# A change to a kernel

A Trainium2 kernel in raw Bass. Each change is traced through the code before it is run; then its result is given, and at the end why.

## The inputs

From the reference program:

~~~python
D_MODEL = 1024
BATCH = 1
SEQ = 512
DEPTH = 1
CTX_LEN = 256
GRID_W = 64
N_HEADS = 16
N_KV_HEADS = 4
GROUP = N_HEADS // N_KV_HEADS
HEAD_DIM = D_MODEL // N_HEADS
ATTN_WIDTH = N_HEADS * HEAD_DIM
KV_WIDTH = N_KV_HEADS * HEAD_DIM
WINDOW = 128
Q_BLOCK = 128
ROPE_BASE = 10000.0
CONV_WIDTH = D_MODEL
CONV_SIZE = 3
N_EXPERTS = 16
EXPERT_FF = D_MODEL
CAPACITY_FACTOR = 2
N_MOD = 6
IN_WIDTH = ATTN_WIDTH + 2 * KV_WIDTH + 3 * CONV_WIDTH + 2 * D_MODEL
EPS = 1e-6
NEG_INF = -1e30
GMLP_WIDTH = 768
GMLP_GROUPS = 4
GMLP_GROUP_DIM = GMLP_WIDTH // GMLP_GROUPS
GMLP_CHUNK = 128
HEAD_DIM_2 = 64
HEADS_PER_GROUP = 4
DILATED_GROUPS = ((128, 1), (512, 4), (2048, 16))
N_ATTN_GROUPS = 3
N_ATTN_HEADS = N_ATTN_GROUPS * HEADS_PER_GROUP
ATTN_WIDTH_2 = N_ATTN_HEADS * HEAD_DIM_2
ATTN_OUT_WIDTH = HEADS_PER_GROUP * HEAD_DIM_2
ATTN_BLOCK = 128
ROPE_THETA = 500000.0
ROT_DIM = HEAD_DIM_2 // 4
N_BRANCHES = 2
D_FF = 2816
CONV_WIDTH_2 = 3
_drawn_inputs = setup_inputs
def setup_inputs(seed=0):
    out = dict(first_inputs(seed))
    for name, value in second_inputs(seed + 1).items():
        if name != "x":
            out[name + "_2"] = value
    return out
def setup_inputs(seed=0):
    import zlib
    import numpy as np
    out = dict(_drawn_inputs(seed))
    spreads = {}
    factors = {'ctx': 3.696,
     'norm1_g': 5.212,
     'attn_sink': 8.0,
     'norm2_g': 6.415,
     'mix_norm_g_2': 4.801,
     'gmlp_norm_g_2': 8.0,
     'ffn_norm_g_2': 11.121,
     'conv_b_2': 31.946,
     'final_norm_g_2': 8.07}
    for name, (base, spread) in spreads.items():
        noise = np.random.default_rng([zlib.crc32(name.encode()), seed]).standard_normal(out[name].shape)
        drawn = base * np.exp(spread * noise) if base else spread * noise
        out[name] = jnp.asarray(drawn.astype(out[name].dtype))
    for name, factor in factors.items():
        out[name] = (out[name] * factor).astype(out[name].dtype)
    return out
~~~

## The kernel

This version passes the check below. Parts that the changes do not touch are left out, as marked.

~~~python
from contextlib import ExitStack
import numpy as np
import concourse.bass as bass
from concourse import mybir
P = 128
T = 512
D = 1024
L = 256
NE = 16
CAP = 64
FF = 2816
F32 = mybir.dt.float32
# ... lines 13 to 17 left out
AX = mybir.AxisListType
TWO_PI_INV = 0.15915494309189535
MAGIC = 12582912.0
C_COS, C_SIN, C_IOTA, C_FREQ, C_SIGN, C_ID = 0, 512, 1024, 1088, 1089, 1090
C_END = C_ID + 128
M_PREV, M_NEXT, M_ID = 0, 128, 256
# ... lines 24 to 26 left out
def two_pi_parts():
    parts, rest = [], 2.0 * np.pi
    for shift in (9, 21, 33):
        p = np.floor(rest * 2.0**shift) / 2.0**shift
        parts.append(float(p))
        rest -= p
    parts.append(float(np.float32(rest)))
    return parts
class Queues:
    def __init__(self, nc, ctx):
# ... lines 37 to 39 left out
        self.sem = {k: ctx.enter_context(nc.semaphore(f"s_{k}")) for k in ("pe", "act", "dve", "pool")}
        self.count = {k: 0 for k in self.sem}
        self.seen = {k: {} for k in self.eng}
        self.ctx = ctx
        self.n_sems = 0
    def wait(self, e, tokens):
# ... lines 46 to 56 left out
    def op(self, e, fn, *tokens, inc=True):
        self.wait(e, tokens)
        if inc:
            self.count[e] += 1
            sem = self.sem[e]
            self.items[e].append(lambda: fn(self.eng[e]).then_inc(sem, 1))
            return (e, sem, self.count[e])
        self.items[e].append(lambda: fn(self.eng[e]))
        return None
    def new_sem(self, name):
        return [name, self.ctx.enter_context(self.nc.semaphore(name)), 0]
    def dma(self, e, out, in_, s, *tokens):
        self.wait(e, tokens)
# ... lines 70 to 78 left out
def build(nc, a, out):
    with ExitStack() as top:
        q = Queues(nc, top)
        sc = ExitStack()
        def sb(name, cols, dt=F32, stack=top, parts=P):
            return stack.enter_context(nc.sbuf_tensor(name, [parts, cols], dt))
        ps = top.enter_context(nc.psum_tensor("ps", [P, 8 * 512], F32))
        def bank(b, lo=0, hi=512):
            return ps[:, b * 512 + lo:b * 512 + hi]
        free = {b: None for b in range(8)}
        def mm(o, l, r, start, stop, *tokens, inc=False):
            return q.op("pe", lambda e: e.matmul(o, l, r, start=start, stop=stop, skip_group_check=True),
                        *tokens, inc=inc)
        def tr(o, i, ident, *tokens, inc=False):
            return q.op("pe", lambda e: e.transpose(o, i, ident), *tokens, inc=inc)
        def act(o, i, f, *tokens, bias=None, scale=None, accum=None):
            kw = {}
            if bias is not None:
                kw["bias"] = bias
            if scale is not None:
                kw["scale"] = scale
            if accum is not None:
                kw["accum_out"] = accum
            return q.op("act", lambda e: e.activation(o, i, f, **kw), *tokens)
        def tt(o, x, y, op, *tokens, e="dve"):
            return q.op(e, lambda g: g.tensor_tensor(o, x, y, op), *tokens)
        def ts(o, x, s1, s2, op0, op1, *tokens, e="dve"):
            return q.op(e, lambda g: g.tensor_scalar(o, x, s1, s2, op0, op1), *tokens)
        def ts1(o, x, s1, op0, *tokens, e="dve"):
            return q.op(e, lambda g: g.tensor_scalar(o, x, s1, None, op0), *tokens)
        def stt(o, x, s, y, op0, op1, *tokens):
            return q.op("dve", lambda g: g.scalar_tensor_tensor(o, x, s, y, op0, op1), *tokens)
        def cp(o, x, *tokens, e="dve"):
            return q.op(e, lambda g: g.tensor_copy(o, x), *tokens)
# ... lines 113 to 127 left out
        def slab(src, nk, cols, pool=None, after=None):
            use = pool or slots
            s = Slab(src, nk, cols, use[slab.n % len(use)], after)
            slab.n += 1
            last = slab.last.get(s.slot[1][0])
            s.prev = last
            slab.last[s.slot[1][0]] = s
            slabs.append(s)
            return s
        slab.n = 0
        slab.last = {}
        def rows(w, k0, nk, c0, nc_):
            return w[k0 * P:(k0 + nk) * P, c0:c0 + nc_].rearrange("(k p) n -> p k n", p=P)
        wsp = []
        wfree = [None, None]
        state = {"nsplit": 0}
        def prepare(s):
# ... lines 145 to 149 left out
            hi, lo = wsp[i]
# ... lines 151 to 161 left out
            s.split = (hi[:, 0:n].rearrange("p (k n) -> p k n", n=s.cols),
                       lo[:, 0:n].rearrange("p (k n) -> p k n", n=s.cols), t2, i)
        plan = []
        def ahead(s):
            prepare(s)
            k = plan.index(s)
            if k + 1 < len(plan) and slabs.index(plan[k + 1]) <= slabs.index(s) + 3:
                prepare(plan[k + 1])
        lb = {"banks": [0, 1], "n": 0}
        def next_bank():
            b = lb["banks"][lb["n"] % len(lb["banks"])]
            lb["n"] += 1
            return b
        late = []
        def flush():
            run = late[:]
            late.clear()
            for f in run:
                f()
        def lin_t(*args):
            for _ in lin_steps(*args):
                pass
        def lin_wide(s, hh, hl, N, evac, *tokens):
            ahead(s)
            nm = s.cols // P
            hi, lo, tok, i = s.split
            bs = [next_bank() for _ in range(nm)]
            done = []
            for k in range(s.nk):
                g = [t[k] if isinstance(t, dict) else t for t in tokens]
                for m in range(nm):
                    c, o = slice(m * P, (m + 1) * P), bank(bs[m], 0, N)
                    mm(o, hi[:, k, c], hh[:, k, 0:N], k == 0, False, free[bs[m]], tok, *g)
                    mm(o, hi[:, k, c], hl[:, k, 0:N], False, False)
                    t = mm(o, lo[:, k, c], hh[:, k, 0:N], False, k == s.nk - 1, inc=k == s.nk - 1)
                    done.append(t)
            wfree[i] = t
            flush()
            for m in range(nm):
                free[bs[m]] = evac(m, bank(bs[m], 0, N), done[m - nm])
        def lin_steps(parts, hh, hl, N, evac, *tokens):
            nm = parts[0].cols // P
            tot = sum(s.nk for s in parts)
            bs = [None] * nm
            if len(parts) > 1:
                bs = [next_bank() for _ in range(nm)]
            base = 0
            for n, s in enumerate(parts):
                ahead(s)
                hi, lo, tok, i = s.split
                for m in range(nm):
                    if bs[m] is None:
                        bs[m] = next_bank()
                    o = bank(bs[m], 0, N)
                    for k in range(s.nk):
                        first, last = base + k == 0, base + k == tot - 1
                        c = slice(m * P, (m + 1) * P)
                        w = (free[bs[m]], tok) if k == 0 else ()
                        g = [t[base + k] if isinstance(t, dict) else t for t in tokens]
                        mm(o, hi[:, k, c], hh[:, base + k, 0:N], first, False, *w, *g)
                        mm(o, hi[:, k, c], hl[:, base + k, 0:N], False, False)
                        t = mm(o, lo[:, k, c], hh[:, base + k, 0:N], False, last,
                               inc=last or (k == s.nk - 1 and m == nm - 1))
                    if m == nm - 1:
                        wfree[i] = t
                    flush()
                    if last:
# ... lines 229 to 234 stand in the diff
            for n, cols in enumerate(toks):
                b = next_bank()
                o = bank(b, 0, s.cols)
                for k in range(s.nk):
                    w = (free[b], tok) if k == 0 else ()
                    g = [t[k] if isinstance(t, dict) else t for t in tokens]
                    mm(o, hh[:, k, cols], hi[:, k, :], k == 0, False, *w, *g)
                    mm(o, hl[:, k, cols], hi[:, k, :], False, False)
                    t = mm(o, hh[:, k, cols], lo[:, k, :], False, k == s.nk - 1, inc=k == s.nk - 1)
                free[b] = evac(n, o, t)
            wfree[i] = t
        cst = sb("cst", C_END)
# ... lines 247 to 253 left out
        onesrow = sb("onesrow", 512)
# ... lines 255 to 265 left out
        X = sb("X", 4096)
        x_d = nc.dram_tensor("x_spill", (P, 4096), F32, kind="Internal").ap()
        s_sp = q.new_sem("s_sp")
        Xv = X[:, :].rearrange("p (c t) -> p c t", t=T)
# ... lines 270 to 278 left out
        ident = cst[:, C_ID:C_ID + 128]
        sc1 = ExitStack()
        wsp[:] = [[sb(f"wsp{i}{h}", 2048, F32R, sc1) for h in "hl"] for i in range(2)]
        H = sb("H", 8192, F32R, sc1)
        M = sb("M", 4096, F32, sc1)
        A = sb("A", 4096, F32, sc1)
        KR = sb("KR", 8192, F32R, sc1)
        V = sb("V", 1536, F32, sc1)
        tb2 = sb("tb2", 1024, F32, sc1)
        tbr = sb("tbr", 512, F32R, sc1)
        mk = sb("mk", M_END1, BF16, sc1)
        Hh = H[:, 0:4096].rearrange("p (c t) -> p c t", t=T)
        Hl = H[:, 4096:8192].rearrange("p (c t) -> p c t", t=T)
# ... lines 292 to 304 left out
        t_id = q.dma("act", ident, a["const_a"][:, C_ID:C_ID + 128], s_id)
        ctok = A[:, 2048:4096].rearrange("p (a d) -> p a d", d=D)
        xtok = M[:, :].rearrange("p (a d) -> p a d", d=D)
        t_ctx = q.dma("act", ctok, a["ctx"][0].rearrange("(a p) d -> p a d", p=P), s_ctx)
# ... lines 309 to 312 left out
        t_cst = q.dma("act", cst[:, 0:C_ID], a["const_a"][:, 0:C_ID], s_cst)
        t_sink = q.dma("act", sink[:, :],
                       a["attn_sink"].rearrange("o g j -> o (g j)").to_broadcast([P, 16]), s_snk)
        t_mask = q.dma("pool", mk[:, :], a["const_b"], s_mask)
        t_ones = q.op("pool", lambda e: e.memset(ones[:, :], 1.0 / D))
        t_eps = q.op("pool", lambda e: e.memset(epst[:, :], 1e-6))
        t_onesrow = q.op("pool", lambda e: e.memset(onesrow[:, :], 1.0))
        t = tr(bank(0, 0, 112), vrow[0:112, :], ident[0:112, 0:112], t_id, t_vec, inc=True)
        t_vt1 = cp(vt1[:, :], bank(0, 0, 112), t)
        free[0] = t_vt1
        bmod = vt1[:, 16:64]
# ... lines 324 to 328 left out
        modv = modT[:, :].rearrange("p (c w) -> p c w", w=2)
        def mod_slab(s, n):
            b = next_bank()
            for k in range(8):
                t = mm(ps[0:2, b * 512:b * 512 + 256], cTv[:, k, :], s.raw[:, k, :], k == 0, k == 7,
                       *((free[b], t_c, s.token) if k == 0 else ()), inc=k == 7)
            s.released = t
            t = cp(mrow[:, :], ps[0:2, b * 512:b * 512 + 256], t, state.get("mrow"))
            for h in range(2):
                t2 = tr(bank(b, 256 + 2 * h, 258 + 2 * h), mrow[:, h * P:(h + 1) * P], ident[0:2, 0:2], t,
                        inc=h == 1)
            state["mrow"] = t2
            for h in range(2):
                c = 2 * n + h
                t = ts1(modv[:, c, :], bank(b, 256 + 2 * h, 258 + 2 * h), bmod[:, c:c + 1], ALU.add, t2)
            free[b] = t
            return t
        def mod_late(s, n):
            i = n % 2
            o = acc2[:, i * 256:i * 256 + 256]
            t = ts1(o, s.raw[:, 0, :], cTv[:, 0, 0:1], ALU.mult, s.token, t_c, state.get(("acc2", i)))
            for k in range(1, 8):
                t = stt(o, s.raw[:, k, :], cTv[:, k, 0:1], o, ALU.mult, ALU.add, t)
# ... lines 352 to 363 stand in the diff
                b = next_bank()
                for i in range(ntile):
                    t = tr(bank(b, i * P, (i + 1) * P), src[:, i, c * P:(c + 1) * P], ident,
                           *((free[b], t_in, t_id) if i == 0 else ()), inc=i == ntile - 1)
                if c % 2:
                    t = cp(dst[:, c, :], bank(b, 0, ntile * P), t)
                else:
                    t = act(dst[:, c, :], bank(b, 0, ntile * P), ACT.Copy, t)
                t_dst[c] = free[b] = t
        class Norm:
            def __init__(self, b, acc, N=T, weights=None, bufs=None, e="dve", after=None):
                self.b, self.N, self.g, self.n, self.e = b, N, weights, 0, e
# ... lines 376 to 378 left out
                self.tok = {0: after, 1: after}
                self.sum = after
            def add(self, c, x, *tokens):
                i = self.n % 2
                o = self.acc if self.n == 0 else self.bufs[i][:, 0:self.N]
                sc_ = None if self.g is None else self.g[:, c:c + 1]
                t = act(o, x, ACT.Square, *tokens, self.sum if self.n == 0 else self.tok[i], scale=sc_)
                if self.n:
                    t = self.tok[i] = tt(self.acc, self.acc, o, ALU.add, t, self.sum, e=self.e)
                self.sum = t
                self.n += 1
            def mean(self):
                self.last = mm(bank(self.b, 0, self.N), ones[:, :], self.acc, True, True, self.sum, t_ones,
                               free[self.b], inc=True)
                return self.last
            def root(self, rs, mean=True):
                if mean:
                    self.mean()
                t = act(rs, bank(self.b, 0, self.N), ACT.Sqrt, self.last, t_eps, bias=epst[:, :])
# ... lines 398 to 400 left out
        def apply(norm, src, gA, evac, *tokens, dst=None):
            N = norm.N
            last = {0: norm.tok[0], 1: norm.tok[1]}
            for c in range(8):
                o = dst[:, c, :] if dst is not None else tb[:, (c % 2) * 512:(c % 2) * 512 + N]
                t = stt(o, src[:, c, 0:N], gA[:, c:c + 1], norm.rs, ALU.mult, ALU.mult, norm.done, *tokens,
                        last[c % 2])
                state["apply"] = t
                last[c % 2] = evac(c, o, t)
            state["tb"] = [last[0], last[1]]
        def split_to(hh, hl, done, gB=None, after=None):
            def f(c, o, t):
                N = o.shape[-1]
                if gB is not None:
                    t = act(o, o, ACT.Identity, t, bias=gB[:, c:c + 1])
                t1 = act(hh[:, c, 0:N], o, ACT.Copy, t, after)
                t2 = tt(hl[:, c, 0:N], o, hh[:, c, 0:N].bitcast(F32), ALU.subtract, t, t1, after, e="pool")
                done[c] = t2
                return t2
            return f
        w_mod, w_in = a["w_mod"][0], a["w_in"][0]
        s_mod = [slab(rows(w_mod, 0, 8, 256 * n, 256), 8, 256) for n in range(8)]
        def sp_slab(w, k0, nk, c0, ncols=256):
            s = slab(rows(w, k0, nk, c0, ncols), nk, ncols)
            plan.append(s)
# ... lines 426 to 442 stand in the diff
        ctxT = A[:, 0:2048].rearrange("p (c t) -> p c t", t=L)
        lb["banks"] = [0, 1, 2, 3]
        for n in range(2):
            mod_slab(s_mod[n], n)
        t_dst = {}
        to_t(ctok, 2, ctxT, t_ctx)
        t_ctxT = dict(t_dst)
        nctx = Norm(6, tb2[:, 0:L], L)
        for c in range(8):
            nctx.add(c, ctxT[:, c, :], t_ctxT[c])
            if c % 4 == 3:
                mod_slab(s_mod[2 + c // 4], 2 + c // 4)
        nctx.root(tb2[:, 0:L])
        state["tb"] = [nctx.tok[0], nctx.tok[1]]
        to_t(xtok, 4, Xv, t_x)
        t_xT = dict(t_dst)
        nx = Norm(7, tb[:, 1024:1536])
        for c in range(8):
            nx.add(c, Xv[:, c, :], t_xT[c])
# ... lines 462 to 464 left out
        state["tb"] = [nx.tok[0], nx.tok[1]]
        sh1, csh1 = modv[:, 0:8, 0], modv[:, 0:8, 1]
        t = stt(gA1[:, :], modv[:, 8:16, 0], 1.0, n1g, ALU.add, ALU.mult, t_mod)
        t_gA = stt(gAc[:, :], modv[:, 8:16, 1], 1.0, n1g, ALU.add, ALU.mult, t_mod)
        t = tr(bank(5, 0, 112), vrow2[0:112, :], ident[0:112, 0:112], t_vec2, inc=True)
        t_vt2 = cp(vt2[:, :], bank(5, 0, 112), t)
        free[5] = t_vt2
# ... lines 472 to 476 left out
        nctx.tok = nx.tok
        apply(nctx, ctxT, gAc, split_to(Hh, Hl, t_ch, csh1), t_gA)
        t_nctx = state["apply"]
        Kh = KR[:, 0:2048].rearrange("p (g t) -> p g t", t=T)
        Kl = KR[:, 2048:4096].rearrange("p (g t) -> p g t", t=T)
        KCh = KR[:, 4096:5120].rearrange("p (g t) -> p g t", t=L)
        KCl = KR[:, 5120:6144].rearrange("p (g t) -> p g t", t=L)
        Q = KR[:, 6144:8192].rearrange("p (i t) -> p i t", t=T)
        Vx = V[:, 0:1024].rearrange("p (a n) -> p a n", n=256)
        Vc = V[:, 1024:1536].rearrange("p (a n) -> p a n", n=256)
        def twice(src, hi, lo, m, N, t):
            tr_ = tbr[:, 0:N]
            t0 = act(tr_, src, ACT.Copy, t, state.get("tbr"))
            for par in range(2):
                g = 2 * m + par
                r = slice(64 * par, 64 * par + 64)
                for half in (slice(0, 64), slice(64, 128)):
                    t1 = act(hi[half, g, :], src[r, :], ACT.Copy, t)
                    t2 = tt(lo[half, g, :], src[r, :], tr_[r, :].bitcast(F32), ALU.subtract, t0)
            state["tbr"] = t2
            return [t1, t2]
        t_kc = []
        def ev_ck(m, o, t):
            s = tb[:, 0:L]
            t = act(s, o, ACT.Copy, t, state["tb"])
            state["tb"] = twice(s, KCh, KCl, m, L, t)
            t_kc.append(state["tb"])
            return t
        lin_wide(s_ck, Hh, Hl, L, ev_ck, t_ch)
        def ev_cv(n, o, t):
            return cp(Vc[:, n, :], o, t)
        lin_n(s_cv, Hh, Hl, [slice(i * P, (i + 1) * P) for i in range(2)], ev_cv)
        t_vc = free[lb["banks"][(lb["n"] - 1) % 2]]
        t_ctx_done = wfree[s_cv.split[3]]
        t_h = {}
        nx.tok = {0: state["tb"], 1: state["tb"]}
        apply(nx, Xv, gA1, split_to(Hh, Hl, t_h, sh1, after=t_ctx_done), t_gA)
        state["tb2"] = t_nctx
        t_spill = q.dma("act", x_d, X[:, :], s_sp, state["apply"])
        cosT, sinT = cst[:, C_COS:C_COS + 512], cst[:, C_SIN:C_SIN + 512]
        half_turn = list(range(16, 32)) + list(range(16))
        def rope(o, t, cos, sin, mask, after):
            u, w = tb2[:, 0:512], tb2[:, 512:1024]
            t1 = q.op("dve", lambda e: e.stream_shuffle(w, o, mask), t, after)
            t2 = tt(u, o, cos, ALU.mult, t, t_cst, after)
            t3 = tt(w, w, sin, ALU.mult, t1, t_cst, e="pool")
            t4 = tt(u, u, w, ALU.add, t2, t3, e="pool")
            return u, t4, t2
        t_kx = []
        def ev_k(m, o, t):
            u, t4, t2 = rope(o, t, cosT, sinT, half_turn, state.get("tb2"))
            state["tb2"] = twice(u, Kh, Kl, m, T, t4)
            t_kx.append(state["tb2"])
            return t2
        lin_wide(s_k, Hh, Hl, T, ev_k, t_h)
        lin_n(s_v, Hh, Hl, [slice(i * P, (i + 1) * P) for i in range(4)], lambda n, o, t: cp(Vx[:, n, :], o, t))
        t_vx = free[lb["banks"][(lb["n"] - 1) % 2]]
        pbuf = [M[:, 0:1280].rearrange("p (i n) -> p i n", n=640), M[:, 1280:2560].rearrange("p (i n) -> p i n", n=640)]
        pTb = M[:, 2560:3840].rearrange("p (c n) -> p c n", n=256)
        oT = A[:, :].rearrange("p (c t) -> p c t", t=T)
        idb = mk[:, M_ID:M_ID + 128]
        sm = small[:, :]
        pair = {"n": 0}
        p_free = [None, None]
        pT_free = [None]
        st_free = [None, None]
        t_oT = {}
        stn = {"n": 0}
        def scores(g, b, jj, t_q):
            lo_, hi_ = max(0, b - 1) * P, min(4, b + 2) * P
            W = hi_ - lo_
            pn = pair["n"] % 2
# ... lines 549 to 578 stand in the diff
                t = tt(su, su, es, ALU.add, t_pn[i])
                t = q.op("dve", lambda e, su=su: e.reciprocal(su, su), t)
                t_pn[i] = ts1(pb[:, i, 0:W + 256], pb[:, i, 0:W + 256], su, ALU.mult, t)
            return (g, b, jj, pn, lo_, W // P, t_pn)
        def turn_p(job):
            g, b, jj, pn, lo_, nch, t_pn = job
            pb = pbuf[pn]
            t_ev = []
            nt = nch + 2
            for c0 in range(0, nt, 2):
# ... lines 589 to 596 stand in the diff
                t2 = act(dst, bank(bk, 0, n), ACT.Copy, t, pT_free[0])
                free[bk] = t2
                t_ev.append(t2)
            p_free[pn] = t
# ... lines 601 to 616 stand in the diff
        z = tb[:, 1024:1538]
        t_z0 = q.op("pool", lambda e: e.memset(tb[:, 1024:1025], 0.0), state["tb"])
        t_z0 = q.op("pool", lambda e: e.memset(tb[:, 1537:1538], 0.0))
        t_y = {}
        prev = {}
        zst = {"free": state["tb"]}
        t_tb0 = state["tb"]
        def between(g):
            t_u = {}
            def ev_u(m, o, t):
                t_u[m] = act(us[:, m, :], o, ACT.Copy, t, t_tb0, prev.get(("z", m)))
                return t_u[m]
            def ev_c(m, o, t):
                c = 2 * g + m
                y = yf[:, c, :]
                t1 = tt(z[:, 1:513], o, us[:, m, :], ALU.mult, t, t_u[m], t_z0, zst["free"])
                prev[("z", m)] = t1
                t = ts1(y, z[:, 0:512], cw[:, c:c + 1], ALU.mult, t1, t_spill)
                t = stt(y, z[:, 1:513], cw[:, 8 + c:9 + c], y, ALU.mult, ALU.add, t)
                t = stt(y, z[:, 2:514], cw[:, 16 + c:17 + c], y, ALU.mult, ALU.add, t)
                prev[("s", m)] = zst["free"] = t
                return t1
            def ev_b(m, o, t):
# ... lines 640 to 682 stand in the diff
        t_att = pT_free[0]
        yh = KR[:, 0:4096].rearrange("p (c t) -> p c t", t=T)
        yl = KR[:, 4096:8192].rearrange("p (c t) -> p c t", t=T)
        state["tb"] = [zst["free"], prev[("z", 0)], prev[("z", 1)]]
        t_ys = {}
        for c in range(8):
            t1 = act(yh[:, c, :], yf[:, c, :], ACT.Copy, t_y[c], state["scores"])
            t_ys[c] = tt(yl[:, c, :], yf[:, c, :], yh[:, c, :].bitcast(F32), ALU.subtract, t1, state["scores"])
        t_reload = q.dma("act", X[:, :], x_d, s_sp, t_ys[7], t_spill)
        t_conv = t_att
        lb["banks"] = [0, 1, 2, 3, 4, 5, 6]
        sg = tb[:, 0:1024].rearrange("p (m t) -> p m t", t=T)
        Mv = M[:, :].rearrange("p (c t) -> p c t", t=T)
        def gate_pair(sl, hh, hl, toks, put, Hh=Hh, Hl=Hl, hook=None):
            for n in range(len(sl)):
                t_g = {}
                def ev_g(m, o, t):
                    t_g[m] = act(sg[:, m, :], o, ACT.Sigmoid, t, state.get("tb"), prev.get(("sg", m)))
# ... lines 701 to 704 left out
                lin_t([sl[n][0]], Hh, Hl, T, ev_g)
                if hook and n == len(sl) - 1:
                    hook()
                lin_t([sl[n][1]], hh, hl, T, ev_p, toks)
# ... lines 709 to 713 left out
        t_gc = wfree[s_gc[3][1].split[3]]
        t_mod = state["mod"]
        t_gA2 = stt(gA2[:, :], modv[:, 32:40, 0], 1.0, n2g, ALU.add, ALU.mult, t_mod)
        g1c, sh2, g2c = modv[:, 16:24, 0], modv[:, 24:32, 0], modv[:, 40:48, 0]
        t_o = {}
        for c in range(8):
            t1 = act(yh[:, c, :], oT[:, c, :], ACT.Copy, t_gc, t_oT[c])
            t_o[c] = tt(yl[:, c, :], oT[:, c, :], yh[:, c, :].bitcast(F32), ALU.subtract, t1, t_gc)
        t_mh = {}
        def split_m(c):
            t1 = act(Hh[:, c, :], Mv[:, c, :], ACT.Copy, state["h_done"], t_m[c])
            t_mh[c] = tt(Hl[:, c, :], Mv[:, c, :], Hh[:, c, :].bitcast(F32), ALU.subtract, t1)
        posi = A[:, 2048:2560].bitcast(I32)
        s_pos = q.new_sem("s_pos")
# ... lines 728 to 752 stand in the diff
            return t, t_m[c]
        def last_gate():
            state["h_done"] = wfree[s_ga[3][0].split[3]]
            for c in range(6):
# ... lines 757 to 762 stand in the diff
        XE = sb("XE", 4096, F32, sc2)
        G = sb("G", 2048, F32R, sc2)
        hs = sb("hs", 1024, F32, sc2)
        hT = sb("hT", 1024, F32, sc2)
        Y = sb("Y", 2048, F32, sc2)
        gr = sb("gr", 512, F32, sc2)
        GT = sb("GT", 1024, F32, sc2)
        rth = sb("rth", 512, F32R, sc2)
        rx = [(sb(f"rx{i}", 2048, F32, sc2), q.new_sem(f"slotx{i}")) for i in range(6)]
        HT = sb("HT", 8192, F32R, sc2)
        rx.append((sb("rx6", 2048, F32, sc2), q.new_sem("slotx6")))
        rtl = sb("rtl", 512, F32R, sc2)
# ... lines 775 to 779 left out
        aft_v = [t_att, state["tb2"], state["tbr"], state["scores"]]
        aft_a = [t_sn, t_cs, t_o[7]]
# ... lines 782 to 784 left out
        first = slab.n
# ... lines 786 to 788 left out
        def xslab(w, k0):
            slot, after = turns[xn["n"] % len(turns)]
            xn["n"] += 1
            return slab(rows(w, k0, 2, 0, 1024), 2, 1024, pool=[slot], after=after)
# ... lines 793 to 805 left out
        for k in range(8):
            t = mm(ps[0:16, 5 * 512:5 * 512 + 1], wrv[:, k, :], sh2[:, k:k + 1], k == 0, k == 7, t_wr, t_mod,
                   free[5], inc=k == 7)
        lbias = small[0:16, 96:97]
        t_lb = free[5] = cp(lbias, ps[0:16, 5 * 512:5 * 512 + 1], t)
# ... lines 811 to 813 left out
        lb["banks"] = [0, 1, 2, 3]
        rt = {}
        def turn_x(c):
            b = 4 + c % 2
            for i in range(4):
                t = tr(bank(b, i * P, (i + 1) * P), Xv[:, c, i * P:(i + 1) * P], ident, t_X[c], free[b], inc=i == 3)
            v = bank(b).rearrange("p (i d) -> p i d", d=P)
            hi, lo = (h[:, :, c * P:(c + 1) * P] for h in htv)
            t0 = act(hi, v, ACT.Copy, t, t_ga)
            rt["ht"] = free[b] = tt(lo, v, hi.bitcast(F32), ALU.subtract, t0, t_ga)
            rt["lg"] = mm(ps[0:16, 6 * 512:7 * 512], wrgv[:, c, :], Xv[:, c, :], c == 0, c == 7, t_wrg,
                          free[6], inc=c == 7)
        for n in range(4):
            def ev_o(m, o, t):
                c = 2 * n + m
                t_X[c] = stt(Xv[:, c, :], o, g1c[:, c:c + 1], Xv[:, c, :], ALU.mult, ALU.add, t, t_reload)
# ... lines 830 to 842 left out
        free[6] = t
# ... lines 844 to 852 left out
        free[b] = t
# ... lines 854 to 857 left out
        for i in range(4):
            t = tr(ps[0:16, 6 * 512 + i * P:6 * 512 + (i + 1) * P], af[:, i * 16:(i + 1) * 16], ident, t_af, free[6],
                   inc=i == 3)
        for i in range(4):
            t2 = tr(bank(5, i * P, (i + 1) * P), rs[:, i * P:(i + 1) * P], ident, n2.done, free[5], inc=i == 3)
        t3 = act(rth[:, :], bank(5), ACT.Copy, t2, last_p1)
# ... lines 864 to 867 left out
        free[6] = t
# ... lines 869 to 877 left out
        for i in range(4):
            t = tr(bank(6, i * 16, (i + 1) * 16), slo[:, i * P:(i + 1) * P], ident[0:16, 0:16], t_slo, free[6],
                   inc=i == 3)
        t_slt = cp(slt[:, :], bank(6, 0, 64), t, aft_v)
        free[6] = t_slt
# ... lines 883 to 891 left out
        def gather(part4):
# ... lines 893 to 902 left out
            for c in range(8):
                b = next_bank()
                for i in range(4):
                    for part in range(2):
                        t = mm(bank(b, 0, 256), htv[part][:, i, c * P:(c + 1) * P], Gq[:, i, :],
                               i == 0 and part == 0, i == 3 and part == 1, t_ht, tg, free[b],
                               inc=i == 3 and part == 1)
# ... lines 910 to 919 left out
        def gate_rows(pr):
            g4 = gr[:, :].rearrange("p (i e j) -> p i e j", e=2, j=64)
            t0 = onehot(g4, 2 * pr, 2, gr_st["free"])
            t0 = tt(g4, g4, af3[:, :, 2 * pr:2 * pr + 2].unsqueeze(3).to_broadcast([P, 4, 2, 64]), ALU.mult, t0)
# ... lines 924 to 965 left out
        def down(pr, toks):
            for k in range(8):
                for dh in range(2):
                    for n in range(2):
                        s = s_exp[2 * pr + n, "d"][k // 2]
                        t = mm(bank(5 + dh)[64 * n:64 * n + 64, :], hTv[n][:, k % 4, k // 4, :],
                               s.raw[:, k % 2, dh * 512:(dh + 1) * 512], k == 0, k == 7,
                               s.token, toks[n], free[5 + dh],
                               inc=(k % 2 == 1 and dh == 1) or k == 7)
# ... lines 975 to 983 left out
        def combine(pr, bs=(7,), hook=None):
            for c in range(8):
                b = bs[c % len(bs)]
                t = mm(bank(b), Yv[pr % 2][:, c * P:(c + 1) * P], GT[:, (pr % 2) * 512:(pr % 2) * 512 + 512], True, True,
                       t_Y[pr], gated[pr], free[b],
                       inc=True)
# ... lines 990 to 1024 left out
        free[0] = t
# ... lines 1026 to 1032 left out
        H = sb("H2", 8192, F32R, sc3)
        Hh = H[:, 0:4096].rearrange("p (c t) -> p c t", t=T)
        Hl = H[:, 4096:8192].rearrange("p (c t) -> p c t", t=T)
        w_in2 = a["w_in_2"][0]
        wsp[:] = [[sb(f"wsq{i}{h}", 2048, F32R, sc3) for h in "hl"] for i in range(2)]
        wfree[:] = [p2, p2]
        def sp3(w, k0, nk, c0, ncols=256):
# ... lines 1040 to 1047 left out
        for jj in range(2):
# ... lines 1049 to 1065 left out
        t_h = {}
# ... lines 1067 to 1069 left out
        apply(nf, Xv, gg, split_to(Hh, Hl, t_h, after=p2), t_gg)
# ... lines 1071 to 1094 left out
        for g in range(4):
            t_ws.append(q.op("pool", lambda e, g=g: e.affine_select(
                out=ws[:, g * P:(g + 1) * P], in_=ws[:, g * P:(g + 1) * P], compare_op=ALU.is_ge, fill=0.0,
                base=0, pattern=[[-1, 128]], channel_multiplier=1), t_gl))
# ... lines 1099 to 1114 left out
        free[b] = t_wsT
# ... lines 1116 to 1131 left out
        for c in range(6):
# ... lines 1133 to 1149 left out
            t0 = tbf[c % 2] = tt(ugv[:, c, :], ugv[:, c, :], o, ALU.mult, tm, t_u[c])
# ... lines 1151 to 1159 left out
        gate_pair(s_g0, yahv, yalv, t_ya, put_a, Hh=Hh, Hl=Hl)
# ... lines 1161 to 1190 left out
        def rope2(o, t):
# ... lines 1192 to 1194 left out
            t3 = tt(w, w, sin2, ALU.mult, t1, t_sn, e="pool")
            t4 = tt(u, u, w, ALU.add, t2, t3, e="pool")
# ... lines 1197 to 1213 left out
        def queries(g, o, t):
            u, t4, t2 = rope2(o, t)
            t0 = act(tbr2[:, :], u, ACT.Copy, t4, ropes["tbr"], t_gm, scale=0.125)
            for i in range(2):
                r = slice(64 * i, 64 * i + 64)
                t1 = act(q2v[0:64, g, i, :], u[r, :], ACT.Copy, t4, ropes["scores"], t_gm, scale=0.125)
                t3 = stt(q2v[64:128, g, i, :], u[r, :], 0.125, tbr2[r, :].bitcast(F32), ALU.mult, ALU.subtract,
# ... lines 1221 to 1224 left out
        def keys(g, o, t):
            u, t4, t2 = rope2(o, t)
            t0 = act(tbr2[:, :], u, ACT.Copy, t4, ropes["tbr"], t_gm)
            for i in range(2):
                r = slice(64 * i, 64 * i + 64)
                for half in (slice(0, 64), slice(64, 128)):
                    t1 = act(k2hv[half, g, i, :], u[r, :], ACT.Copy, t4, ropes["scores"], t_gm)
                    t3 = tt(k2lv[half, g, i, :], u[r, :], tbr2[r, :].bitcast(F32), ALU.subtract, t0,
# ... lines 1233 to 1236 left out
        def scores2(r, jj):
            res = []
            for i in range(2):
                sbk = 2 + 2 * i
                S0 = bank(sbk)
                qa = q2v[:, 0, i, r:T:4]
# ... lines 1243 to 1245 left out
                for g in (1, 2):
                    S1 = bank(sbk + 1, (g - 1) * P, g * P)
                    qa = q2v[:, g, i, r:T:4]
# ... lines 1249 to 1255 left out
        def softmax2(toks):
            t_pn = []
            for i in range(2):
                sbk = 2 + 2 * i
                S = ps[:, sbk * 512:sbk * 512 + 768]
                mx, nm, su = small[:, 96 + i:97 + i], small[:, 98 + i:99 + i], small[:, 100 + i:101 + i]
# ... lines 1262 to 1271 left out
        def turn2(t_pn):
            t_ev = []
            for c0 in (0, 2, 4):
                bk = 6 + (c0 // 2) % 2
# ... lines 1276 to 1284 left out
        def values2(r, jj, t_ev):
            ob = bank(1, 0, P)
# ... lines 1287 to 1304 left out
        fill = gates1()
        scored = turned = None
        for jj in range(2):
# ... lines 1308 to 1329 left out
        for _ in fill:
# ... lines 1331 to 1370 left out
        apply(n3, Xv, ffng, split_to(Hh, Hl, t_h3, after=t_ga), t_X3[7])
# ... lines 1372 to 1429 left out
        for c0 in (0, 4):
# ... lines 1431 to 1448 left out
        for i, c0, te in tk_out:
# ... lines 1450 to 1474 left out
    ang = np.concatenate([ar, ar, ac, ac], -1).astype(f)
# ... lines 1476 to 1513 left out
~~~

## The check

Each version is built for the chip and then run in the instruction-level simulator with its race detector on. The run must end, and the outputs must be finite and agree with the reference within bounds. A version can fail by a data race, a semaphore race, a deadlock, NaN or inf, wrong values, a read of memory that it has not written, or a refusal by the build. The simulator fills memory that was never written with NaN and refuses most reads of bytes that still belong to an earlier tile.

## Change 1, to the kernel above

~~~diff
--- before.py
+++ after.py
@@ -229,6 +229,24 @@
                         free[bs[m]] = evac(m, o, t)
                     yield
                 base += s.nk
+        def lin_units(s, hh, hl, N, evac, *tokens):
+            for m in range(s.cols // P):
+                ahead(s)
+                hi, lo, tok, i = s.split
+                b = next_bank()
+                o = bank(b, 0, N)
+                c = slice(m * P, (m + 1) * P)
+                for k in range(s.nk):
+                    g = [t[k] if isinstance(t, dict) else t for t in tokens]
+                    mm(o, hi[:, k, c], hh[:, k, 0:N], k == 0, False, free[b], tok, *g)
+                    mm(o, hi[:, k, c], hl[:, k, 0:N], False, False)
+                    t = mm(o, lo[:, k, c], hh[:, k, 0:N], False, k == s.nk - 1, inc=k == s.nk - 1)
+                    if k == s.nk - 1:
+                        wfree[i] = t
+                        free[b] = evac(m, o, t)
+                        flush()
+                    if k % 2:
+                        yield
         def lin_n(s, hh, hl, toks, evac, *tokens):
             ahead(s)
             hi, lo, tok, i = s.split
@@ -352,12 +370,12 @@
             s.released = t
             def pe():
                 for h in range(2):
-                    t2 = mm(bank(1, 256 + h, 257 + h), o[:, h * P:(h + 1) * P], onesrow[:, 0:1], True, True, t,
-                            free[1], t_onesrow, inc=h == 1)
+                    t2 = mm(bank(5, 256 + h, 257 + h), o[:, h * P:(h + 1) * P], onesrow[:, 0:1], True, True, t,
+                            free[5], t_onesrow, inc=h == 1)
                 state[("acc2", i)] = t2
-                state["mod"] = tt(modv[:, 2 * n:2 * n + 2, 0], bank(1, 256, 258), bmod[:, 2 * n:2 * n + 2], ALU.add,
-                                  t2, free[1])
-                free[1] = [state["mod"], free[1]] if free[1] else state["mod"]
+                state["mod"] = tt(modv[:, 2 * n:2 * n + 2, 0], bank(5, 256, 258), bmod[:, 2 * n:2 * n + 2], ALU.add,
+                                  t2, free[5])
+                free[5] = [state["mod"], free[5]] if free[5] else state["mod"]
             late.append(pe)
         def to_t(src, ntile, dst, t_in):
             for c in range(8):
@@ -426,17 +444,21 @@
             return s
         s_ck, s_cv = sp_slab(w_in, 0, 8, 1024), sp_slab(w_in, 0, 8, 1280)
         s_k, s_v = sp_slab(w_in, 0, 8, 1024), sp_slab(w_in, 0, 8, 1280)
-        s_q, s_conv, s_mod2 = [], [], []
+        s_q, s_conv, s_mod2 = {}, {}, []
+        def q_slab(g, m):
+            s_q[g, m] = sp_slab(w_in, 0, 8, 256 * g + P * m, P)
+        def mod2_slab():
+            n = 8 + len(s_mod2)
+            s_mod2.append(slab(rows(w_mod, 0, 8, 256 * n, 256), 8, 256))
+        q_slab(0, 0)
         for g in range(4):
-            s_q.append(sp_slab(w_in, 0, 8, 256 * g))
-            three = []
+            q_slab(g, 1)
             for j in (0, 2, 1):
-                three.append(sp_slab(w_in, 0, 8, 1536 + 1024 * j + 256 * g))
-                n = 8 + len(s_mod2)
-                s_mod2.append(slab(rows(w_mod, 0, 8, 256 * n, 256), 8, 256))
-            n += 1
-            s_mod2.append(slab(rows(w_mod, 0, 8, 256 * n, 256), 8, 256))
-            s_conv.append(three)
+                s_conv[g, j] = sp_slab(w_in, 0, 8, 1536 + 1024 * j + 256 * g)
+                mod2_slab()
+                if j == 2 and g < 3:
+                    q_slab(g + 1, 0)
+            mod2_slab()
         s_gc = [(sp_slab(w_in, 0, 8, 5632 + 256 * n), sp_slab(a["w_proj_conv"][0], 0, 8, 256 * n)) for n in range(4)]
         s_ga = [(sp_slab(w_in, 0, 8, 4608 + 256 * n), sp_slab(a["w_proj_attn"][0], 0, 8, 256 * n)) for n in range(4)]
         s_wo = [sp_slab(a["w_out"][0], 0, 8, 256 * n) for n in range(4)]
@@ -549,30 +571,38 @@
             pair["n"] += 1
             pb = pbuf[pn]
             base = 8 * pn
-            t_pn = []
+            t_pn, S_ = [], {}
             for i in range(2):
                 idx = 2 * jj + i
                 h = 4 * g + idx
-                sbk = 2 + 2 * i
-                S0, S1 = bank(sbk, 512 - W, 512), bank(sbk + 1, 0, 256)
+                if i:
+                    w0, c0 = 4 * 512, 3 * 512 + 256
+                else:
+                    w0, c0 = 3 * 512 - W, 3 * 512
+                S0, S1 = ps[:, w0:w0 + W], ps[:, c0:c0 + 256]
                 qa = Q[:, idx, b * P:(b + 1) * P]
-                mm(S0, qa, Kh[:, g, lo_:hi_], True, False, t_q, t_kx, free[sbk], free[sbk + 1])
+                mm(S0, qa, Kh[:, g, lo_:hi_], True, False, t_q, t_kx, free[2 + 2 * i], free[3])
                 mm(S0, qa, Kl[:, g, lo_:hi_], False, False)
                 if b > 0:
-                    mm(bank(sbk, 512 - W, 512 - W + P), idb, mk[:, M_PREV:M_PREV + P], False, b == 3, t_mask)
+                    mm(ps[:, w0:w0 + P], idb, mk[:, M_PREV:M_PREV + P], False, b == 3, t_mask)
                 if b < 3:
-                    mm(bank(sbk, 512 - P, 512), idb, mk[:, M_NEXT:M_NEXT + P], False, True, t_mask)
-                mm(S1, qa, KCh[:, g, :], True, False, t_kc)
+                    mm(ps[:, w0 + W - P:w0 + W], idb, mk[:, M_NEXT:M_NEXT + P], False, True, t_mask)
+                mm(S1, qa, KCh[:, g, :], True, False, t_kc, free[3])
                 t = mm(S1, qa, KCl[:, g, :], False, True, inc=True)
-                state["scores"] = t
-                S = ps[:, sbk * 512 + 512 - W:sbk * 512 + 768]
+                state["scores"] = state["scores", jj] = t
+                S_[i] = (h, ps[:, min(w0, c0):min(w0, c0) + W + 256])
+            for i in range(2):
+                h, S = S_[i]
+                mx = sm[:, base + i:base + i + 1]
+                t = q.op("dve", lambda e, mx=mx, S=S: e.reduce_max(mx, S, axis=AX.X), t, p_free[pn])
+            for i in range(2):
+                h, S = S_[i]
                 mx, nm = sm[:, base + i:base + i + 1], sm[:, 16 + base + i:17 + base + i]
                 su, es = sm[:, 32 + base + i:33 + base + i], sm[:, 48 + base + i:49 + base + i]
-                t = q.op("dve", lambda e, mx=mx, S=S: e.reduce_max(mx, S, axis=AX.X), t, p_free[pn])
                 t = ts(nm, mx, sink[:, h:h + 1], -1.0, ALU.max, ALU.mult, t, t_sink, p_free[pn])
                 t1 = act(es, sink[:, h:h + 1], ACT.Exp, t, bias=nm)
                 t = act(pb[:, i, 0:W + 256], S, ACT.Exp, t, p_free[pn], bias=nm, accum=su)
-                free[sbk] = free[sbk + 1] = t
+                free[2 + 2 * i] = free[3] = t
                 t_pn.append([t, t1])
             for i in range(2):
                 su, es = sm[:, 32 + base + i:33 + base + i], sm[:, 48 + base + i:49 + base + i]
@@ -589,8 +619,9 @@
                 bk = 6 + (c0 // 2) % 2
                 for c in range(c0, min(nt, c0 + 2)):
                     for i in range(2):
+                        p0 = c * P if i == 0 else (c + 2) % nt * P
                         t = tr(bank(bk, (c - c0) * 256 + i * P, (c - c0) * 256 + (i + 1) * P),
-                               pb[:, i, c * P:(c + 1) * P], ident, t_pn, free[bk],
+                               pb[:, i, p0:p0 + P], ident, t_pn, free[bk],
                                inc=c == min(nt, c0 + 2) - 1 and i == 1)
                 n = (min(nt, c0 + 2) - c0) * 256
                 dst = M[:, 2560 + c0 * 256:2560 + c0 * 256 + n]
@@ -601,16 +632,16 @@
             return job + (t_ev,)
         def values(job):
             g, b, jj, pn, lo_, nch, t_pn, t_ev = job
-            ob = bank(1, 0, P)
+            ob = bank(5, 0, P)
             nt = nch + 2
             for c in range(nt):
                 vv = Vx[:, lo_ // P + c, g * 64:(g + 1) * 64] if c < nch else Vc[:, c - nch, g * 64:(g + 1) * 64]
                 for i in range(2):
                     t = mm(ob[64 * i:64 * i + 64, :], vv, pTb[:, c, i * P:(i + 1) * P], c == 0, c == nt - 1,
-                           t_ev[c // 2], t_vx, t_vc, free[1], inc=c == nt - 1 and i == 1)
+                           t_ev[c // 2], t_vx, t_vc, free[5], inc=c == nt - 1 and i == 1)
             pT_free[0] = t
             t = act(oT[:, 2 * g + jj, b * P:(b + 1) * P], ob, ACT.Copy, t)
-            free[1] = t
+            free[5] = t
             t_oT[2 * g + jj] = t
         yf = Xv
         us = tb[:, 0:1024].rearrange("p (m t) -> p m t", t=T)
@@ -640,43 +671,53 @@
                 c = 2 * g + m
                 t_y[c] = tt(yf[:, c, :], yf[:, c, :], o, ALU.mult, t, prev[("s", m)])
                 return t_y[c]
-            for j, ev in enumerate((ev_u, ev_c, ev_b)):
-                yield from lin_steps([s_conv[g][j]], Hh, Hl, T, ev)
-                mod_late(s_mod2[4 * g + j], 8 + 4 * g + j)
-                yield
+            yield from q_units(g, 1)
+            yield from lin_units(s_conv[g, 0], Hh, Hl, T, ev_u)
+            mod_late(s_mod2[4 * g], 8 + 4 * g)
+            yield from lin_units(s_conv[g, 2], Hh, Hl, T, ev_c)
+            mod_late(s_mod2[4 * g + 1], 9 + 4 * g)
+            if g < 3:
+                yield from q_units(g + 1, 0)
+            yield from lin_units(s_conv[g, 1], Hh, Hl, T, ev_b)
+            mod_late(s_mod2[4 * g + 2], 10 + 4 * g)
             mod_late(s_mod2[4 * g + 3], 11 + 4 * g)
-            yield
-        scored = turned = None
-        for g in range(4):
-            t_q = []
-            def ev_q(m, o, t):
+        t_q = {}
+        def q_units(g, m):
+            def ev_q(_, o, t):
                 u, t4, t2 = rope(o, t, cosT, sinT, half_turn, state.get("tb2"))
                 t0 = act(tbr[:, :], u, ACT.Copy, t4, state.get("tbr"), scale=0.125)
                 for par in range(2):
                     r = slice(64 * par, 64 * par + 64)
                     i = 2 * m + par
-                    t1 = act(Q[0:64, i, :], u[r, :], ACT.Copy, t4, state.get("scores"), scale=0.125)
+                    t1 = act(Q[0:64, i, :], u[r, :], ACT.Copy, t4, state.get(("scores", m)), scale=0.125)
                     t3 = stt(Q[64:128, i, :], u[r, :], 0.125, tbr[r, :].bitcast(F32), ALU.mult, ALU.subtract,
-                             t0, state.get("scores"))
+                             t0, state.get(("scores", m)))
                 state["tbr"] = t3
                 state["tb2"] = [t1, t3]
-                t_q.append([t1, t3])
+                t_q[g, m] = [t1, t3]
                 return t2
-            lb["banks"] = [0, 1]
-            lin_t([s_q[g]], Hh, Hl, T, ev_q, t_h)
-            lb["banks"] = [0]
-            fill = between(g)
+            yield from lin_units(s_q[g, m], Hh, Hl, T, ev_q, t_h)
+        def fills():
+            for g in range(4):
+                yield from between(g)
+        lb["banks"] = [0, 1]
+        for _ in q_units(0, 0):
+            pass
+        fill = fills()
+        scored = turned = None
+        for g in range(4):
             for n in range(8):
-                new = scores(g, n // 2, n % 2, t_q)
-                next(fill)
+                new = scores(g, n % 4, n // 4, t_q[g, n // 4])
+                next(fill, None)
+                next(fill, None)
                 if turned:
                     values(turned)
+                next(fill, None)
                 turned = turn_p(scored) if scored else None
                 scored = new
-                if n in (1, 4):
-                    next(fill)
-            for _ in fill:
-                pass
+                next(fill, None)
+        for _ in fill:
+            pass
         flush()
         values(turned)
         values(turn_p(scored))
@@ -728,25 +769,40 @@
         t_pos = q.dma("act", posi, a["positions_2"].to_broadcast([P, T]), s_pos, t_o[7])
         cos2, sin2 = cst[:, C_COS:C_COS + 512], cst[:, C_SIN:C_SIN + 512]
         ang, tn, nh, nl = (A[:, 512 * i:512 * i + 512] for i in range(4))
-        t = cp(ang, posi, t_pos, t_o[7])
-        t = ts1(ang, ang, cst[:, C_FREQ:C_FREQ + 1], ALU.mult, t, t_cst)
-        t = ts1(tn, ang, TWO_PI_INV, ALU.mult, t)
-        t = ts1(tn, tn, MAGIC, ALU.add, t)
-        t = ts1(tn, tn, MAGIC, ALU.subtract, t)
-        t = ts(nh, tn, 1.0 / 2048, MAGIC, ALU.mult, ALU.add, t)
-        t = ts(nh, nh, MAGIC, 2048.0, ALU.subtract, ALU.mult, t)
-        t = tt(nl, tn, nh, ALU.subtract, t)
-        for cpart in two_pi_parts():
-            for nn in (nh, nl):
-                t = stt(ang, nn, -cpart, ang, ALU.mult, ALU.add, t)
-        t = ts(ang, ang, float(np.float32(3.1415925)), float(np.float32(-3.1415925)), ALU.min, ALU.max, t)
-        t1 = act(tn, ang, ACT.Abs, t)
-        t1 = ts(tn, tn, -1.0, float(np.pi / 2), ALU.mult, ALU.add, t1)
-        t = act(sin2, ang, ACT.Sin, t1, state["tb2"])
-        t_cs = act(cos2, tn, ACT.Sin, t1, state["tb2"])
-        t_sn = ts1(sin2, sin2, cst[:, C_SIGN:C_SIGN + 1], ALU.mult, t_cs)
+        def trig():
+            t = cp(ang, posi, t_pos, t_o[7])
+            t = ts1(ang, ang, cst[:, C_FREQ:C_FREQ + 1], ALU.mult, t, t_cst)
+            yield
+            t = ts1(tn, ang, TWO_PI_INV, ALU.mult, t)
+            yield
+            t = ts1(tn, tn, MAGIC, ALU.add, t)
+            yield
+            t = ts1(tn, tn, MAGIC, ALU.subtract, t)
+            yield
+            t = ts(nh, tn, 1.0 / 2048, MAGIC, ALU.mult, ALU.add, t)
+            yield
+            t = ts(nh, nh, MAGIC, 2048.0, ALU.subtract, ALU.mult, t)
+            yield
+            t = tt(nl, tn, nh, ALU.subtract, t)
+            yield
+            for cpart in two_pi_parts():
+                for nn in (nh, nl):
+                    t = stt(ang, nn, -cpart, ang, ALU.mult, ALU.add, t)
+                    yield
+            t = ts(ang, ang, float(np.float32(3.1415925)), float(np.float32(-3.1415925)), ALU.min, ALU.max, t)
+            yield
+            t1 = act(tn, ang, ACT.Abs, t)
+            t1 = ts(tn, tn, -1.0, float(np.pi / 2), ALU.mult, ALU.add, t1)
+            t = act(sin2, ang, ACT.Sin, t1, state["tb2"])
+            t_cs = act(cos2, tn, ACT.Sin, t1, state["tb2"])
+            t_sn = ts1(sin2, sin2, cst[:, C_SIGN:C_SIGN + 1], ALU.mult, t_cs)
+            angles["t"] = [t_cs, t_sn]
+        angles = {}
+        trig_steps = trig()
         def put_second(c, o, s, t, tg):
             t = tt(s, o, s, ALU.mult, t, tg)
+            for _ in range(4):
+                next(trig_steps, None)
             t_m[c] = tt(Mv[:, c, :], Mv[:, c, :], s, ALU.add, t)
             if c > 5:
                 split_m(c)
@@ -757,6 +813,9 @@
                 split_m(c)
         gate_pair(s_ga, yh, yl, t_o, put_second, hook=last_gate)
         state["tb"] = [t_m[6], t_m[7]]
+        for _ in trig_steps:
+            pass
+        t_cs, t_sn = angles["t"]
         t_ga = wfree[s_ga[3][1].split[3]]
         sc1.close()
         sc2 = ExitStack()
~~~

### Trace

1. Hunks in order.
- `lin_units`: new generator, one bank per m from `next_bank()`, four yields per m.
- `mod_late.pe`: bank 1 becomes bank 5, columns 256..258.
- Slabs: Q slabs are now 128 wide, keyed (g,m), in a new order.
- `scores`: both heads are packed into banks 2..4, and bank 3 is shared. Reduces come after all the matmuls. New key `("scores", jj)`.
- `turn_p`: source column `p0` for head 1.
- `values`: bank 1 becomes bank 5.
- `between`, `q_units`, main loop: order b = n%4, jj = n//4, four `next(fill)` per trip, banks [0,1].
- `trig`: made a generator, stepped from `put_second` and drained afterwards.

2. Layout of the scores, W = 256 (b=0,3) or 384.
- Head 0: w0 = 1536−W, in bank 2. c0 = 1536, bank 3 columns 0..256. S = [1536−W, 1792), window then context.
- Head 1: w0 = 2048, bank 4. c0 = 1792, bank 3 columns 256..512. S starts at min = 1792 and has length W+256, context then window, at most 2432.
- Each matmul output lies inside one bank.

3. Does the second `start=True` in bank 3 spoil head 0's context scores? The Trainium skill, "PSUM — Partial Sum Buffer", states that such a matmul clears bits over the bank, not data, and that matmuls complete in program order. Head 0's two-matmul group ends before head 1's begins, so its data stays.

4. Bank 3 collisions.
- The first `reduce_max` waits on `t`, the last matmul of head 1, so TensorE is finished. The second waits on the first.
- The third loop, i=0: `ts(nm...)` waits on the second reduce, `es` runs, then `t = act(pb..., S, Exp)` reads banks 2 and 3.
- For i=1, `ts` waits on `t`, which is now head 0's Exp, and head 1's Exp follows it. No VectorE PSUM read overlaps a ScalarE one.
- `free[2]` is Exp 0. `free[4]` and `free[3]` are Exp 1. The next head 0 matmul waits on `free[2], free[3]`, which covers both.
- The mx read in `ts` for i=0 is ordered by the token chain. mx is rewritten after `p_free[pn]`.

5. `turn_p` index for head 1, where pb is [ctx0, ctx1, win...]. With nt=5: c=0→2, 1→3, 2→4, 3→0, 4→1. With nt=4: 2, 3, 0, 1. `values` expects window chunks for c<nch and `Vc[c-nch]` after that, and both mappings agree.

6. Fill count. Each g offers 32 nexts. `between(g)` yields q(g,1) 4, u 8, c 8, q(g+1,0) 4 and b 8, which is 32 (28 for g=3). The generator stops at yield 32, and the two trailing `mod_late` calls run at the first next of g+1.
- `ev_q` for (g,1) is called at k=7, before yield 4, so in trip n=0. `t_q[g,1]` is first needed at n=4.
- q(g+1,0) occupies yields 21..24, trip n=5, and `t_q[g+1,0]` is needed at the next n=0.
- No key is missing.

7. Q overwrites.
- q(g+1,0) writes Q[:,0..1] in n=5. Its readers are the scores with jj=0, n=0..3, and `("scores",0)` is the last matmul of n=3. Covered.
- q(g,1) writes Q[:,2..3] in n=0 and waits on `("scores",1)`, which is n=7 of g−1. For g=0 it is None and there is no earlier reader of those bytes in the printed lines.
- `rope` waits on `state["tb2"]`, and `tbr` on `state["tbr"]`. Both chains are unchanged.

8. Slab order. The list is q00, then per g: q(g,1), conv0, mod, conv2, mod, q(g+1,0), conv1, mod, mod. The consumption order in `between` is the same. The key `s_conv[g,2]` goes with `ev_c`, matching the old list (0,2,1).
- Lookahead distances in `slabs` are q→conv0 1, conv0→conv2 2, conv2→q 2, q→conv1 1 and conv1→next q 3, all within `+3`.
- Released-token timing: preparing conv2 at the start of conv0 needs its slot's predecessor. Preparing q(g+1,1) at the start of conv1 jumps over two mod slabs that are not yet consumed, as the old conv1→s_q step did.
- The slot count and the body of `prepare` are left out. `ahead` is now called once per m, and `prepare` was already called twice per slab through the lookahead.

9. `wfree[i]` in `lin_units` is set at the end of every m, not only the last. When slab s starts, `ahead` prepares the next slab into the other wsp buffer. Its last user, the previous slab, has finished all m, so `wfree` holds that slab's final matmul. The buffer of s itself is refilled only at the start of the next slab.

10. Bank 5.
- Before attention it was last used by `t_vt2`, recorded in `free[5]`. With `lb["banks"]` at [0,1], nothing else uses it.
- `values` waits on `free[5]`, then sets it to its ScalarE copy.
- `pe()` waits on `free[5]` in both the matmul and the `tt`, then stores `[state["mod"], free[5]]`.
- `pe()` runs from `flush()` after a complete group in bank 0 or 1. `values` has no yield inside it, so no `start` lands inside an open group.
- The interleaved groups in `lin_units` sit in banks 0 and 1, which scores (2..4), values (5) and turn (6,7) never touch.

11. `acc2` tokens with delayed flush.
- `mod_late` 4g (buffer 0) is flushed at the end of c m=0, and 4g+1 (buffer 1) at the end of q(g+1,0), or b m=0 for g=3.
- 4g+2 and 4g+3 come after b, see those tokens, and are flushed at the end of q(g+1,1), before 4(g+1) is traced. The last pair is flushed by `flush()` after the loop.
- No buffer is rewritten with its `pe` pending.

12. Pipeline and `t_oT`.
- In trip n, `values(turned)` precedes `turn_p(scored)`, so `pT_free` is current.
- `scores` n uses pbuf[pn] and waits on `p_free[pn]`, set by the turn of job n−2 in trip n−1.
- `t_oT[c]` now ends at b=3 as before, and oT is written only by ScalarE copies.
- After the loop, `state["scores"]` is the last scores matmul, and `t_att` follows the last values.

13. `trig`. It has 7 + 8 + 1 = 16 yields, so four `put_second` calls reach yield 16 and the fifth runs the tail. `angles["t"]` is set before it is read.
- The first op waits on `t_pos, t_o[7]`, and each later op chains on its local `t`, which is separate from `put_second`'s `t`.
- `t_m[c]` still waits on its own product.
- `state["tb2"]` is read later but is still the last q rope token, so the writes to cos2 and sin2 follow the last reads of cosT and sinT.
- Is A touched in `gate_pair(s_ga...)`? Its operands are yh, yl, H, M and sg, so A is free.
- Cross-engine cycle? The ScalarE Abs waits on an earlier-traced VectorE op. Every token that `trig` waits on names an already traced instruction, so `trig` adds no cycle among the queues.
- `aft_a` uses `t_sn, t_cs`, which are assigned before it.

14. No fault was found in the printed lines. The riskiest new access is bank 3 shared by two heads. It is closed by the reduces waiting on head 1's last matmul and by `free[2 + 2 * i] = free[3] = t`. The remaining doubt is slot release in the omitted `prepare`. The forecast is a pass.

Verdict before the run: it passes the check (chance of passing: 77 in 100).

### Result

The version passed the check.

## Why change 1 passed

A near version failed with a data race:

~~~text
PsumBankConflict: PSUM bank conflict (core 0): DVE READ(ps) and the earlier PE WRITE(ps) both use PSUM bank 3, partitions 0-31, and nothing orders them: the earlier instruction is PE instruction #406 and engine DVE is only synchronized with PE instructions through #401.
Prior Instruction I-6648 :  PE Matmult out=[dt.float32@ps_set+1792:[[4096, 128], [1, 256]]] in=[dt.float32r@KR_set+5120:[[8192, 128], [1, 256]], dt.float32r@KR_set+6656:[[8192, 128], [1, 128]]] start_tensor_calc=False stop_tensor_calc=True tile_size=(128, 128) tile_position=(0, 0)  update:S[s_pe]++1
[cut]
~~~

From that version to this one (the hunks that bear on the fault; 2 others are left out):

~~~diff
--- before.py
+++ after.py
@@ -580,8 +580,7 @@
                 else:
                     w0, c0 = 3 * 512 - W, 3 * 512
-                bk = (2 + 2 * i, 3)
                 S0, S1 = ps[:, w0:w0 + W], ps[:, c0:c0 + 256]
                 qa = Q[:, idx, b * P:(b + 1) * P]
-                mm(S0, qa, Kh[:, g, lo_:hi_], True, False, t_q, t_kx, free[bk[0]])
+                mm(S0, qa, Kh[:, g, lo_:hi_], True, False, t_q, t_kx, free[2 + 2 * i], free[3])
                 mm(S0, qa, Kl[:, g, lo_:hi_], False, False)
                 if b > 0:
@@ -589,15 +588,20 @@
                 if b < 3:
                     mm(ps[:, w0 + W - P:w0 + W], idb, mk[:, M_NEXT:M_NEXT + P], False, True, t_mask)
-                mm(S1, qa, KCh[:, g, :], True, False, t_kc, free["ctx", i])
+                mm(S1, qa, KCh[:, g, :], True, False, t_kc, free[3])
                 t = mm(S1, qa, KCl[:, g, :], False, True, inc=True)
                 state["scores"] = state["scores", jj] = t
-                S = ps[:, min(w0, c0):min(w0, c0) + W + 256]
+                S_[i] = (h, ps[:, min(w0, c0):min(w0, c0) + W + 256])
+            for i in range(2):
+                h, S = S_[i]
+                mx = sm[:, base + i:base + i + 1]
+                t = q.op("dve", lambda e, mx=mx, S=S: e.reduce_max(mx, S, axis=AX.X), t, p_free[pn])
+            for i in range(2):
+                h, S = S_[i]
                 mx, nm = sm[:, base + i:base + i + 1], sm[:, 16 + base + i:17 + base + i]
                 su, es = sm[:, 32 + base + i:33 + base + i], sm[:, 48 + base + i:49 + base + i]
-                t = q.op("dve", lambda e, mx=mx, S=S: e.reduce_max(mx, S, axis=AX.X), t, p_free[pn])
                 t = ts(nm, mx, sink[:, h:h + 1], -1.0, ALU.max, ALU.mult, t, t_sink, p_free[pn])
                 t1 = act(es, sink[:, h:h + 1], ACT.Exp, t, bias=nm)
                 t = act(pb[:, i, 0:W + 256], S, ACT.Exp, t, p_free[pn], bias=nm, accum=su)
-                free[bk[0]] = free["ctx", i] = free[3] = t
+                free[2 + 2 * i] = free[3] = t
                 t_pn.append([t, t1])
             for i in range(2):
~~~

The change packs both heads' context scores into PSUM bank 3: head 0 at columns 1536..1792, head 1 at `c0 = 3 * 512 + 256` = 1792..2048. The Trainium skill, "PSUM — Partial Sum Buffer", gives the rule: two engines on one bank × quadrant collide even at disjoint columns.

In the near version `reduce_max` stood inside the matmul loop, so head 0's reduce waited only on head 0's last matmul while head 1's matmuls wrote bank 3. The message names the write: `ps_set+1792`, 256 wide, `stop_tensor_calc=True`, from `KR_set+5120` (`KCl`, g=0) and `KR_set+6656` (Q index 1, b=0), which is head 1's `mm(S1, qa, KCl[:, g, :], False, True, inc=True)`. That is #406; VectorE is synchronized only through #401, and 406 − 401 = 5 is head 1's matmul count at b=0. The reader's line is cut from the message, but #401 is then head 0's last matmul, and the VectorE read of bank 3 that waits only on it is head 0's `reduce_max`.

Here both reduces run in a second loop, and the first waits on `t`, head 1's last matmul. The third loop chains head 1's `ts` on head 0's Exp, and `free[2 + 2 * i] = free[3] = t` leaves head 1's Exp in `free[3]` for the next matmuls. The original kernel needed none of this: `sbk = 2 + 2 * i` gave each head its own banks. No chip run is shown.

The trace in hindsight. Step 4 decided it: the first `reduce_max` waits on head 1's last matmul, and `free[3]` ends as head 1's Exp. Step 6 is false in "g+1" for the last group: for g=3 the generator yields 4+8+8+8 = 28 times, so the trailing `mod_late` calls run at the 29th next, in trip n=7 of g=3 itself. Steps 8 and 9 rested on left-out lines (`prepare`, the slot count), and steps 7 and 13 partly on omitted bodies. The pass settles slot release and the repeated `ahead` per m in the simulator only.

To carry over. When two matmul results are packed into disjoint columns of one PSUM bank × quadrant, check that the first VectorE or ScalarE read waits on the last matmul into it, or that the later matmul waits on every earlier read of the bank, that the VectorE and ScalarE reads of the bank are ordered with each other, and that the bank's free token is its last reader.
